# A change to a kernel

A Trainium2 kernel in raw Bass. Each change is traced through the code before it is run; then its result is given, and at the end why.

## The inputs

From the reference program:

~~~python
D_MODEL = 1024
BATCH = 1
SEQ = 1024
DEPTH = 1
D_PLE = 256
D_MIX = D_MODEL
ATTN_HEADS = 8
HEAD_DIM = 64
D_ATTN = ATTN_HEADS * HEAD_DIM
POOL_WINDOWS = (2, 4, 8, 16)
POOL_GROUPS = len(POOL_WINDOWS)
D_POOL = D_MIX - D_ATTN
POOL_CH = D_POOL // POOL_GROUPS
D_IN = 3 * D_ATTN + ATTN_HEADS + D_POOL
D_FF = int(math.ceil(8 * D_MODEL / 3 / 256) * 256)
Q_BLOCK = 128
RMS_EPS = 1e-6
DEPTH_2 = 2
CHUNK = 64
MEM_LEN = 256
MEM_HEADS = 4
MEM_W = MEM_HEADS * HEAD_DIM
MIX_W = D_MODEL
BR_W = MIX_W - MEM_W
A_HEADS = BR_W // HEAD_DIM
B_HEADS = BR_W // (2 * HEAD_DIM)
LORA_W = 64
LORA_A = 64
N_A = DEPTH_2 // 2
N_B = DEPTH_2 - N_A
A_SHIFT = 3 * BR_W + LORA_W + LORA_A
A_IN = A_SHIFT + BR_W + 2 * MEM_W
B_IN = 2 * BR_W + 2 * MEM_W
NORM_EPS = 1e-6
LNX_EPS = 64e-5
_drawn_inputs = setup_inputs
def setup_inputs(seed=0):
    out = dict(first_inputs(seed))
    for name, value in second_inputs(seed + 1).items():
        if name != "x":
            out[name + "_2"] = value
    return out
def setup_inputs(seed=0):
    import zlib
    import numpy as np
    out = dict(_drawn_inputs(seed))
    spreads = {}
    factors = {'mem_norm_2': 8.0,
     'a_w2_2': 8.398,
     'a_lnx_b_2': 13.529,
     'b_lam_k1_2': 4.654,
     'b_subln_2': 15.966,
     'a_a0_2': 6.11,
     'a_k_k_2': 6.032,
     'a_k_a_2': 4.831,
     'a_lnx_w_2': 4.992,
     'kv_norm_2': 3.589}
    for name, (base, spread) in spreads.items():
        noise = np.random.default_rng([zlib.crc32(name.encode()), seed]).standard_normal(out[name].shape)
        drawn = base * np.exp(spread * noise) if base else spread * noise
        out[name] = __import__('jax').numpy.asarray(drawn.astype(out[name].dtype))
    for name, factor in factors.items():
        out[name] = (out[name] * factor).astype(out[name].dtype)
    return out
~~~

## The kernel

This version passes the check below. Parts that the changes do not touch are left out, as marked.

~~~python
import itertools
import math
from contextlib import ExitStack
import numpy as np
import concourse.bass as bass
import concourse.mybir as mybir
F32 = mybir.dt.float32
F32R = mybir.dt.float32r
F16 = mybir.dt.float16
I32 = mybir.dt.int32
ALU = mybir.AluOpType
ACT = mybir.ActivationFunctionType
# ... lines 13 to 15 left out
S = 1024
KT = D // P
ST = S // P
# ... lines 19 to 33 left out
BT = BR // P
LORA = 64
LNX_EPS = 64e-5
CH = 64
# ... lines 38 to 50 left out
    def up(self, event, by=1):
        self.n += by
        assert not self.first or event not in self.table, event
        self.table[event] = self.n
        return self.sem, by
# ... lines 56 to 71 left out
    def up(self, event, by=1):
        return self.shared.up((self.name, event), by)
# ... lines 74 to 90 left out
def over_pairs(mask, n=BT):
    return mask.unsqueeze(1).broadcast_to((mask.shape[0], n, mask.shape[1]))
# ... lines 93 to 105 left out
        self.ps = ctx.enter_context(nc.psum_tensor("ps", [P, 8, HALF], F32))
# ... lines 107 to 113 left out
        self.ident, self.ones, self.block64 = self.const(P), self.const(P), self.const(P)
        self.n_vec = sum(n for _, n in VEC_ROWS)
        self.vecs = self.const(self.n_vec)
        self.vec, at = {}, 0
# ... lines 118 to 124 left out
        self.up, self.upi, self.eye = self.const(CH), self.const(CH), self.const(CH)
# ... lines 126 to 194 left out
    def __init__(self, k, one=False):
        super().__init__(k)
        self.one = one
# ... lines 198 to 259 left out
class Begin(Step):
# ... lines 261 to 269 left out
        at = 0
# ... lines 271 to 281 left out
    def pool(self, pool):
# ... lines 283 to 287 left out
        pool.affine_select(k.ident, k.ident, [[-1, P]], ALU.not_equal, 1.0, base=0,
                           channel_multiplier=1).then_inc(*s.made.up("ident"))
# ... lines 290 to 292 left out
class Vectors(Step):
# ... lines 294 to 296 left out
    def pe(self, pe):
        k, s, ps = self.k, self.s, self.k.ps
# ... lines 299 to 301 left out
        pe.transpose(ps[:, 3, P:2 * P], self.rows[:, 1, :], k.ident).then_inc(*s.turn.up("vecs"))
        k.free[3] = ("step_dve", "vecs")
    def dve(self, dve):
        k, s, ps = self.k, self.s, self.k.ps
# ... lines 306 to 309 left out
class Constants(Step):
    def __init__(self, k):
        super().__init__(k)
        at = k.R
        self.keep = k.at(at + 256, BR)
# ... lines 315 to 319 left out
    def pool(self, pool):
# ... lines 321 to 330 left out
        pool.memset(self.keep, 1.0).then_inc(*s.made.up("sets"))
# ... lines 332 to 339 left out
        pool.affine_select(self.keep[0:12], self.keep[0:12], [[1, BR]], ALU.is_ge, 0.0, base=0,
                           channel_multiplier=-64).then_inc(*s.made.up("keep"))
        pool.wait_ge(*s.made.at("keep"))
# ... lines 343 to 345 left out
    def dve(self, dve):
# ... lines 347 to 366 left out
        dve.tensor_copy(k.eye16, k.eye).then_inc(*s.step_dve.up("masks"))
# ... lines 368 to 373 left out
class Operand:
    def __init__(self, hi, lo, ready):
        self.hi, self.lo, self.ready, self.waited = hi, lo, ready, set()
    def wait(self, pe, s, q, h):
        if (q, h) not in self.waited:
            self.waited.add((q, h))
# ... lines 380 to 382 left out
    def __init__(self, k, i, row, dma, junk, hi, lo, col, n_cols=D):
        super().__init__(k)
        self.i, self.row, self.dma, self.junk, self.hi, self.lo = i, row, dma, junk, hi, lo
        self.n = n_cols // P
        self.ss, self.r = col[:, 0:1], col[:, 1:2]
        self.bank = 4 + 2 * (i % 2)
# ... lines 389 to 391 left out
        act.activation(self.junk, self.row, ACT.Square, accum_out=self.ss).then_inc(*s.row_sq.up(self.id))
# ... lines 393 to 401 left out
class TurnRow(Step):
    def __init__(self, k, row):
        super().__init__(k)
        self.row = row
    def pe(self, pe):
        k, s, row = self.k, self.s, self.row
        pe.wait_ge(*s.made.at("ident"))
# ... lines 409 to 417 left out
        self.row = row
# ... lines 419 to 421 left out
        s, row = self.s, self.row
# ... lines 423 to 425 left out
        s, row = self.s, self.row
# ... lines 427 to 431 left out
        self.acc, self.out, self.bank, self.width, self.summed = acc, out, bank, width, summed
# ... lines 433 to 446 left out
class SumSquares(Step):
    def __init__(self, k, tiles, acc, waits=()):
        super().__init__(k)
        self.tiles, self.acc, self.waits = tiles, acc, waits
# ... lines 451 to 464 left out
    def dve(self, dve):
        s = self.s
        for j in range(1, len(self.tiles)):
# ... lines 468 to 470 left out
            dve.tensor_tensor(self.acc, self.acc, self.turns[j][0], ALU.add).then_inc(*s.sq_added.up((self.id, j)))
class Weights:
    def __init__(self, k, src, nk, n, gain=None):
        self.k, self.s, self.src, self.nk, self.n, self.gain = k, k.s, src, nk, n, gain
        self.id = k.new_id()
        self.slot = self.before = self.last = None
        self.begun = False
    def place(self, slot, before):
        k, at = self.k, self.k.RING + slot * self.k.SLOT
        self.slot, self.before = slot, before
# ... lines 481 to 486 left out
class Load(Step):
# ... lines 488 to 490 left out
    def sp(self, sp):
# ... lines 492 to 494 left out
        sp.dma_start(w.raw, w.src).then_inc(*s[f"dma_w{w.slot}"].up(w.id, 16))
# ... lines 496 to 525 left out
        self.bank = k.next_bank()
# ... lines 527 to 531 left out
        self.bank = bank
# ... lines 533 to 563 left out
        self.bank = k.next_bank()
# ... lines 565 to 568 left out
        self.bank = bank
# ... lines 570 to 596 left out
    def __init__(self, k, of, units, act_later=False):
        super().__init__(k)
        self.of, self.at, self.weights, self.act_later = of, units, of.weights, act_later
# ... lines 600 to 663 left out
class EvictSquares(Evict):
# ... lines 665 to 684 left out
    def dve(self, dve, st):
        s = self.s
        n, buf, was = self.turns[st.id]
        if n:
# ... lines 689 to 691 left out
            dve.tensor_tensor(self.acc[st.h], self.acc[st.h], buf, ALU.add).then_inc(*s.sq_added.up((self.id, st.h, n)))
class EvictForget(Evict):
# ... lines 694 to 704 left out
    def dve(self, dve, st):
# ... lines 706 to 709 left out
        dve.tensor_scalar(self.dst[0:ATT_H, st.span], st.out[0:ATT_H], self.bias, None, ALU.add).then_inc(*s.copied_dve.up(st.id))
class EvictShift(Evict):
# ... lines 712 to 721 left out
    def dve(self, dve, st):
# ... lines 723 to 740 left out
        dve.scalar_tensor_tensor(self.dst(j)[:, st.span], dz, self.mu[:, j:j + 1], zt[:, 1:HALF + 1],
                                 ALU.mult, ALU.add).then_inc(*s.shifted.up(st.id))
# ... lines 743 to 745 left out
        self.bufs, self.r, self.rstd_ids, self.row = bufs, r, rstd_ids, row
# ... lines 747 to 769 left out
class EvictGate(EvictStore):
# ... lines 771 to 787 left out
    def pool(self, pool, st):
# ... lines 789 to 792 left out
        pool.tensor_tensor(self.buf(st), self.buf(st), self.gated, ALU.add).then_inc(*s.stage_gated.up(st.id))
# ... lines 794 to 800 left out
        self.of = of
# ... lines 802 to 807 left out
class EvictEmbedding(Evict):
# ... lines 809 to 825 left out
    def dve(self, dve, st):
# ... lines 827 to 832 left out
        dve.tensor_tensor(k.x[:, st.i, st.span], k.x[:, st.i, st.span], b, ALU.add).then_inc(*s.gated.up(st.id))
class Residual(Step):
# ... lines 835 to 845 left out
    def pool(self, pool):
        k, s, j, q = self.k, self.s, self.j, self.j - 2
        if self.y is not None and j < KT and not self.alone:
            pool.wait_ge(*s.y_scaled.at((self.key, j)))
            pool.tensor_tensor(k.x[:, j, self.span], k.x[:, j, self.span], self.y[:, j, self.span], ALU.add).then_inc(*s.x_added.up((self.key, j)))
# ... lines 851 to 868 left out
    def dve(self, dve):
# ... lines 870 to 875 left out
        if self.x_op and q >= 0:
# ... lines 877 to 880 left out
            if self.acc is not None and q:
# ... lines 882 to 884 left out
                dve.tensor_tensor(self.acc, self.acc, self.turns[q][0], ALU.add).then_inc(*s.sq_added.up((self.key, q)))
        if self.y is not None and j < KT and self.alone:
            dve.wait_ge(*s.y_scaled.at((self.key, j)))
            dve.tensor_tensor(k.x[:, j, self.span], k.x[:, j, self.span], self.y[:, j, self.span], ALU.add).then_inc(*s.x_added_dve.up((self.key, j)))
# ... lines 889 to 899 left out
        self.z, self.a, self.one, self.copied = z, a, one, copied
# ... lines 901 to 923 left out
class Pooling(Step):
    def __init__(self, k, u, sums, inv, pw, mix, copied):
        super().__init__(k)
        self.u, self.sums, self.inv, self.pw, self.mix, self.copied = u, sums, inv, pw, mix, copied
# ... lines 928 to 947 left out
    def group_dve(self, dve, g):
        s, u = self.s, self.u
        win, src = 2 << g, u[:, g, :]
# ... lines 951 to 953 left out
        while step < win:
            to = bufs[0]
            bufs.reverse()
            dve.tensor_tensor(to[:, LEAD:], cur[:, LEAD:], cur[:, LEAD - step:LEAD + S - step],
                              ALU.add).then_inc(*s.step_dve.up(("sum", g, step)))
# ... lines 959 to 964 left out
        dve.tensor_tensor(cur[:, first], cur[:, first], src[:, first], ALU.subtract).then_inc(*s.step_dve.up(("less", g)))
# ... lines 966 to 975 left out
        self.of, self.g = of, g
# ... lines 977 to 982 left out
        self.of, self.g, self.bank = of, g, 4 + 2 * (g % 2)
# ... lines 984 to 1002 left out
        self.tiles, self.r, self.rstd_id = tiles, r, rstd_id
# ... lines 1004 to 1009 left out
class MixSplit(Step):
    def __init__(self, k, key, j, q, h, src, op, factor, waits):
        super().__init__(k)
        self.q, self.key, self.j, self.h, self.src, self.op, self.factor, self.waits = q, key or self.id, j, h, src, op, factor, waits
# ... lines 1014 to 1016 left out
    def dve(self, dve):
        s, j, q, span = self.s, self.j, self.q, self.span
        if j is not None:
            for name, event in self.waits(j):
                dve.wait_ge(*s[name].at(event))
            if self.factor(j) is not None:
                dve.tensor_tensor(self.src[j][:, span], self.src[j][:, span], self.factor(j), ALU.mult).then_inc(*s.mixed.up((self.key, j)))
# ... lines 1024 to 1027 left out
    def act(self, act):
        s, j, span = self.s, self.j, self.span
        if j is not None:
# ... lines 1031 to 1035 left out
            act.copy(self.op.hi[j][:, span], self.src[j][:, span]).then_inc(*s.hi_of_x.up((self.key, j)))
# ... lines 1037 to 1042 left out
def mix_split(k, h, src, op, factor, waits, tiles=tuple(range(KT))):
    steps = [MixSplit(k, None, tiles[0], None, h, src, op, factor, waits)]
    for j, q in zip((*tiles[1:], None, None), (None, *tiles)):
        steps.append(MixSplit(k, steps[0].key, j, q, h, src, op, factor, waits))
# ... lines 1047 to 1085 left out
class Down(Step):
# ... lines 1087 to 1090 left out
        self.bank = 4 + self.id % 4
# ... lines 1092 to 1112 left out
    def dve(self, dve):
# ... lines 1114 to 1117 left out
        else:
            dve.wait_ge(*s.y_added.at((self.p - 1, self.o, self.h)))
            dve.tensor_tensor(y, y, self.out, ALU.add).then_inc(*s.y_added.up((self.p, self.o, self.h)))
# ... lines 1121 to 1145 left out
        self.rows, self.f, self.h, self.op, self.bank = rows, f, h, op, (2 * f + h) % 4
# ... lines 1147 to 1177 left out
        self.acc, self.h, self.bank, self.summed = acc, h, bank, summed
# ... lines 1179 to 1195 left out
class Dma(Step):
    def __init__(self, k, out, src, name, events=()):
        super().__init__(k)
        self.out, self.src, self.name, self.events = out, src, name, events
    def event(self):
        return self.name, self.id
    def sp(self, sp):
# ... lines 1203 to 1205 left out
        sp.dma_start(self.out, self.src).then_inc(*s[self.name].up(self.id, 16))
# ... lines 1207 to 1209 left out
        self.i, self.row, self.events, self.bank = i, rows[:, i % 4, :], events, 4 + 2 * (i % 2)
# ... lines 1211 to 1241 left out
class Attention:
    def __init__(self, k, n, q, keys, v, out, sc, pt, on, nkeys, bias, diff=False, out_banks=2, ready=lambda i, iq: ()):
        self.k, self.s, self.id = k, k.s, k.new_id()
        self.n, self.q, self.keys, self.v, self.out, self.nkeys, self.bias, self.diff = n, q, keys, v, out, nkeys, bias, diff
        self.out_banks, self.ready, self.waited = out_banks, ready, set()
        self.sc, self.pt, self.on = k.at(sc, 4, S), k.at(pt, 2, HALF), k.at(on, 2, P)
        self.heads = 1 if diff else 2
# ... lines 1249 to 1255 left out
    def steps(self, fill=lambda t, place: []):
        part = lambda kind, t, *more: [kind(self.k, self, *divmod(t, ST), *more)]
# ... lines 1258 to 1292 left out
        after = divmod(min(i * ST + iq + 1, self.n * ST - 1), ST)
# ... lines 1294 to 1311 left out
        self.of, self.i, self.iq = of, i, iq
class Scores(AttentionStep):
# ... lines 1314 to 1318 left out
    def pe(self, pe):
        k, s, of, i, iq = self.k, self.s, self.of, self.i, self.iq
        nk = of.nkeys(iq)
        for name, event in of.ready(i, iq):
            if (name, event) not in of.waited:
                of.waited.add((name, event))
# ... lines 1325 to 1338 left out
    def dve(self, dve):
        k, s, of, i, iq = self.k, self.s, self.of, self.i, self.iq
# ... lines 1341 to 1343 left out
        for h in range(2):
            s4 = of.stat(iq, h)
            dve.wait_ge(*s.scored.at((of.id, i, iq, h)))
            add, event = of.bias.bias(of, i, iq, h)
# ... lines 1348 to 1356 left out
        s, of, i, iq = self.s, self.of, self.i, self.iq
# ... lines 1358 to 1362 left out
class Normalise(AttentionStep):
    def dve(self, dve):
        k, s, of, i, iq = self.k, self.s, self.of, self.i, self.iq
# ... lines 1366 to 1371 left out
        if of.diff:
# ... lines 1373 to 1376 left out
            dve.scalar_tensor_tensor(of.sc[:, a, 0:nk], of.sc[:, b, 0:nk], s1[:, 0:1], of.sc[:, a, 0:nk],
                                     ALU.mult, ALU.add).then_inc(*s.combined.up((of.id, i, iq, 0)))
# ... lines 1379 to 1384 left out
        k, s, of, i, iq = self.k, self.s, self.of, self.i, self.iq
# ... lines 1386 to 1405 left out
        k, s, of = self.k, self.s, self.of
# ... lines 1407 to 1413 left out
        k, s, of = self.k, self.s, self.of
# ... lines 1415 to 1422 left out
        k, s, of, i, iq = self.k, self.s, self.of, self.i, self.iq
# ... lines 1424 to 1431 left out
class TurnOut(AttentionStep):
    def place(self):
        k, of = self.k, self.of
# ... lines 1435 to 1439 left out
    def pe(self, pe):
        k, s, of, i, iq = self.k, self.s, self.of, self.i, self.iq
        b, to = self.place()
# ... lines 1443 to 1445 left out
        pe.transpose(to, of.on[:, iq % 2, :], k.ident).then_inc(*s.turned_out.up((of.id, i, iq)))
        k.free[b] = ("out_copied", (of.id, i, iq))
    def act(self, act):
        k, s, of, i, iq = self.k, self.s, self.of, self.i, self.iq
        b, src = self.place()
        act.wait_ge(*s.turned_out.at((of.id, i, iq)))
        act.copy(of.out(i, iq), src).then_inc(*s.out_copied.up((of.id, i, iq)))
# ... lines 1453 to 1455 left out
        self.cb, self.bb = k.at(at, 2, S), [k.at(b, S) for b in bufs]
# ... lines 1457 to 1505 left out
class MemoryAttention:
# ... lines 1507 to 1512 left out
        self.on = k.at(at + 2048, 2, P)
# ... lines 1514 to 1518 left out
    def slots(self):
        kinds = (MemoryOut, 3), (MemoryValues, 2), (MemoryTurn, 1), (MemoryScores, 0)
# ... lines 1521 to 1526 left out
        self.of, self.t = of, t
        self.i, self.iq = divmod(t, ST)
    def pe(self, pe):
        k, s, of, t, iq = self.k, self.s, self.of, self.t, self.iq
# ... lines 1531 to 1546 left out
        k, s, of, t = self.k, self.s, self.of, self.t
# ... lines 1548 to 1551 left out
        k, s, of, t = self.k, self.s, self.of, self.t
# ... lines 1553 to 1559 left out
class MemoryTurn(Step):
    def __init__(self, k, of, t):
        super().__init__(k)
        self.of, self.t = of, t
    def pe(self, pe):
        k, s, of, t = self.k, self.s, self.of, self.t
        for h in range(2):
            pe.wait_ge(*s.exped.at(of.key(t, h)))
            k.bank_free(pe, 4 + h)
            for j in range(2):
                ins = pe.transpose(k.ps[:, 4 + h, j * P:(j + 1) * P], of.sc[:, 2 * (t % 2) + h, j * P:(j + 1) * P], k.ident)
# ... lines 1571 to 1573 left out
        k, s, of, t = self.k, self.s, self.of, self.t
# ... lines 1575 to 1579 left out
        k, s, of, t = self.k, self.s, self.of, self.t
# ... lines 1581 to 1588 left out
class MemoryValues(Step):
    def __init__(self, k, of, t):
        super().__init__(k)
        self.of, self.t = of, t
        self.i = t // ST
    def pe(self, pe):
        k, s, of, t, b = self.k, self.s, self.of, self.t, 6 + self.t % 2
# ... lines 1596 to 1598 left out
        for h in range(2):
            o = slice(self.i * P + 64 * h, self.i * P + 64 * h + 64)
# ... lines 1601 to 1605 left out
    def dve(self, dve):
        k, s, of, t, b = self.k, self.s, self.of, self.t, 6 + self.t % 2
# ... lines 1608 to 1611 left out
        for h in range(2):
            o = slice(64 * h, 64 * h + 64)
            ins = dve.tensor_scalar(of.on[:, t % 2, o], k.ps[:, b, o], of.stat(t, h)[:, 3:4], None, ALU.mult)
        ins.then_inc(*s.scaled_out.up(of.key(t)))
class MemoryOut(Step):
    def __init__(self, k, of, t):
        super().__init__(k)
        self.of, self.t = of, t
        self.i, self.iq = divmod(t, ST)
    def pe(self, pe):
        k, s, of, t, b = self.k, self.s, self.of, self.t, 6 + self.t % 2
        pe.wait_ge(*s.scaled_out.at(of.key(t)))
        pe.transpose(k.ps[:, b, P:2 * P], of.on[:, t % 2, :], k.ident).then_inc(*s.turned_out.up(of.key(t)))
    def act(self, act):
        k, s, of, t, b = self.k, self.s, self.of, self.t, 6 + self.t % 2
# ... lines 1627 to 1656 left out
class Rwkv(Step):
    def __init__(self, k, rkv, lora, rooms, kkn_at):
# ... lines 1659 to 1663 left out
        self.ar, self.ak = ([buf(*sh) for _ in range(2)] for sh in ((BT, 2, CH), (BT, 2 * CH)))
        lr = buf(2 * BT, 2 * CH)
        self.lr, self.rs12 = [lr[:, i * BT:(i + 1) * BT, :] for i in range(2)], lr.rearrange("p a b -> p (a b)")[:, 0:S]
# ... lines 1667 to 1673 left out
        self.bb, self.kb, self.vc = buf(), buf(), buf()
        self.vt, self.kt, self.bt, self.xt = ([buf() for _ in range(2)] for _ in range(4))
        self.z = [buf() for _ in range(2)]
        self.x16, self.xt16, self.w16 = ([buf(BT, CH, dtype=F16) for _ in range(2)] for _ in range(3))
        self.l16, self.r16 = buf(BT, CH, dtype=F16), self.w16
        self.levels16 = [buf(6, BT * CH, dtype=F16).rearrange("p l (a b) -> p l a b", a=BT) for _ in range(2)]
        self.rhs, self.g, self.st = buf(), buf(), buf()
# ... lines 1681 to 1683 left out
        self.m3 = over_pairs(k.at(k.up_col, 2 * CH), 3)
        self.arf = self.ar_e.rearrange("p a b c -> p a (b c)")
# ... lines 1686 to 1695 left out
    def bank(self, b, n=BT, w=CH):
        return self.k.ps[:, b, 0:n * w].rearrange("p (a b) -> p a b", a=n)
# ... lines 1698 to 1706 left out
    def run_parts(self, make):
        parts = {}
        for part, m in self.order():
            if (part, m) not in parts:
                parts[part, m] = make[part](m)
            next(parts[part, m])
        for (part, m), g in parts.items():
            assert next(g, None) is None, (part, m)
# ... lines 1715 to 1717 left out
        k, s, ps = self.k, self.s, self.k.ps
# ... lines 1719 to 1734 left out
        k, s, ps = self.k, self.s, self.k.ps
# ... lines 1736 to 1741 left out
        dve.tensor_scalar(self.half_of_k_a, k.vec["a_k_a_2"], 0.5, None, ALU.mult).then_inc(*s.step_dve.up("half_k_a"))
        dve.wait_ge(*s.step_dve.at("half_k_a"))
        dve.memset(self.st, 0.0).then_inc(*s.state.up(-1))
        self.run_parts(dict(L=lambda m: self.low_rank_dve(dve, m), E=lambda m: self.elementwise_dve(dve, m), P=lambda m: self.products_dve(dve, m),
                            I=lambda m: self.inverse_dve(dve, m), S=lambda m: self.state_dve(dve, m)))
    def pool(self, pool):
        self.run_parts(dict(L=lambda m: self.nothing(2), E=lambda m: self.elementwise_pool(pool, m), P=lambda m: self.products_pool(pool, m),
                            I=lambda m: self.nothing(13), S=lambda m: self.nothing(4)))
# ... lines 1750 to 1762 stand in the diff
        return self.s[name].at(event)
    def low_rank_pe(self, pe, m):
        k, s = self.k, self.s
        for half in range(2):
            pe.wait_ge(*self.freed(0))
            pe.wait_ge(*self.freed(1))
            for p in range(3):
                for dst, b, o in (("tw", 0, slice(0, LORA)), ("ta", 1, slice(LORA, P))):
                    q = 3 * half + p
                    ins = pe.matmul(self.bank(b, 3, 2 * CH)[:, p, :], self.wa2[o, q * P:(q + 1) * P],
                                    self.lora[o, m * CH:(m + 2) * CH], start=True, stop=True)
                    if p == 2:
                        ins.then_inc(*s.low_rank.up((dst, m, half)))
            k.free[0], k.free[1] = ("biased_tw", (m, half)), ("biased_ta", (m, half))
            yield
    def low_rank_dve(self, dve, m):
        k, s = self.k, self.s
        for half in range(2):
            pairs = slice(3 * half, 3 * half + 3)
            for dst, b, to, bias in (("tw", 0, self.tw, k.vec["a_w0_2"]), ("ta", 1, self.ta, k.vec["a_a0_2"])):
                dve.wait_ge(*s.low_rank.at((dst, m, half)))
                dve.tensor_tensor(to[:, pairs], self.bank(b, 3, 2 * CH), over_tokens(bias[:, pairs], 2 * CH),
                                  ALU.add).then_inc(*s["biased_" + dst].up((m, half)))
            yield
    def low_rank_act(self, act, m):
        s = self.s
        for half in range(2):
            pairs = slice(3 * half, 3 * half + 3)
            for dst, to in (("tw", self.tw), ("ta", self.ta)):
                act.wait_ge(*s["biased_" + dst].at((m, half)))
                self.k.act_set = None
                act.activation(to[:, pairs], to[:, pairs], ACT.Tanh, scale=0.5).then_inc(*s.tanh.up((dst, m, half)))
            yield
    def chunk(self, m):
        tok = slice(m * CH, (m + 1) * CH)
        return [part[:, :, tok] for part in self.rkv]
    def elementwise_pool(self, pool, m):
# ... lines 1800 to 1812 left out
        pool.tensor_tensor(self.kb, self.kp, self.pinv, ALU.mult).then_inc(*s.e_kb.up(m))
# ... lines 1814 to 1828 left out
    def elementwise_dve(self, dve, m):
        s = self.s
        rC, kC, vC = self.chunk(m)
        of_pair = slice((m % 2) * CH, (m % 2 + 1) * CH)
# ... lines 1833 to 1838 left out
        dve.tensor_scalar(self.ld, self.tw[:, :, of_pair], -0.5 * DECAY_C, -0.5 * DECAY_C, ALU.mult, ALU.add).then_inc(*s.step_dve.up(("ld", m)))
        dve.wait_ge(*s.step_dve.at(("ld", m)))
        dve.tensor_tensor_scan(self.run.rearrange(flat), self.reset.rearrange(flat), self.ld.rearrange(flat), 0.0,
                               ALU.mult, ALU.add).then_inc(*s.e_run.up(m))
        yield
        dve.wait_ge(*s.tanh.at(("ta", m - m % 2, 1)))
        dve.scalar_tensor_tensor(self.kp, rate, -1.0, self.half_k_a, ALU.add, ALU.mult).then_inc(*s.step_dve.up(("kp", m)))
        dve.wait_ge(*s.step_dve.at(("kp", m)))
        dve.scalar_tensor_tensor(self.kp, self.kp, 1.0, kC, ALU.add, ALU.mult).then_inc(*s.e_kp.up(m))
        dve.scalar_tensor_tensor(self.nb, rate, 1.0, kk, ALU.add, ALU.mult).then_inc(*s.e_nb.up(m))
# ... lines 1849 to 1857 left out
        dve.scalar_tensor_tensor(self.bb, self.nb, -0.5, self.pinv, ALU.mult, ALU.mult).then_inc(*s.e_bb.up(m))
# ... lines 1859 to 1868 left out
        pe.wait_ge(*self.freed(3))
        pe.wait_ge(*s.e_rk.at(m))
        pe.matmul(self.bank(3), k.block64, self.rk.rearrange("p a b -> p (a b)"), start=True, stop=True).then_inc(*s.e_sum.up(m))
        k.free[3] = ("bonus", m)
        yield
    def products_pe(self, pe, m):
        k, s = self.k, self.s
        pe.wait_ge(*s.e_ar.at(m))
# ... lines 1877 to 1895 stand in the diff
        k, s = self.k, self.s
        i = m % 2
        dve.wait_ge(*s.p_lr.at(m))
        if m > 1:
            dve.wait_ge(*s.s_y.at(m - 2))
        dve.tensor_tensor(self.lr[i][:, 0:3, :], self.bank(0, 3, 2 * CH), self.m3, ALU.mult)
        dve.tensor_tensor(self.lr[i][:, 3:6, :], self.bank(1, 3, 2 * CH), self.m3, ALU.mult).then_inc(*s.lr.up(m))
        dve.wait_ge(*s.inv_l.at(m))
        self.split_levels(dve, m, 0, 1)
        dve.wait_ge(*s.p_ak.at(m))
        dve.tensor_tensor(self.ak[i][:, 0:3, :], self.bank(2, 3, 2 * CH), self.m3, ALU.mult)
        dve.tensor_tensor(self.ak[i][:, 3:6, :], self.bank(3, 3, 2 * CH), self.m3, ALU.mult).then_inc(*s.ak.up(m))
# ... lines 1908 to 1917 left out
    def products_pool(self, pool, m):
# ... lines 1919 to 1925 left out
        pool.tensor_copy(self.ar[i], self.ar_e)
# ... lines 1927 to 1931 left out
    def products_act(self, act, m):
        s = self.s
        i = m % 2
        act.wait_ge(*s.lr.at(m))
        if m:
            act.wait_ge(*s.levels.at((m - 1, 1)))
        act.copy(self.l16, self.lr[i][:, :, 0:CH]).then_inc(*s.inv_l.up(m))
# ... lines 1939 to 1941 left out
        for n, dst in enumerate((self.vt[i], self.kt[i], self.bt[i])):
            act.wait_ge(*s.p_turn.at((m, n)))
            act.copy(dst, self.bank(n % 2)).then_inc(*s.turned_bkv.up((m, n)))
            yield
    def inverse_pe(self, pe, m):
        k, s, i = self.k, self.s, m % 2
        b, bt = 4 + 2 * i, 5 + 2 * i
        x16, xt16, w16, eyes = self.x16[i], self.xt16[i], self.w16[i], over_pairs(k.eye16)
# ... lines 1950 to 1956 stand in the diff
            if lev == 1:
# ... lines 1958 to 1981 stand in the diff
        k, s, i = self.k, self.s, m % 2
        b, eyes = 4 + 2 * i, over_pairs(k.eye16)
        if m > 1:
            dve.wait_ge(*s.i_fix.at(m - 2))
        dve.wait_ge(*s.levels.at((m, 0)))
        dve.tensor_tensor(self.xt16[i], self.levels16[i][:, 0], eyes, ALU.add).then_inc(*s.inv_xt0.up(m))
        dve.wait_ge(*s.i_x.at((m, 0)))
        dve.tensor_tensor(self.x16[i], self.bank(b), eyes, ALU.add).then_inc(*s.inv_x0.up(m))
        yield
        for lev in range(1, 6):
            dve.wait_ge(*s.i_w.at((m, lev)))
            dve.tensor_tensor(self.w16[i], self.bank(b), eyes, ALU.add).then_inc(*s.inv_w.up((m, lev)))
            yield
            yield
        dve.wait_ge(*s.i_rest.at(m))
        dve.tensor_tensor(self.r16[i], self.bank(b), self.z[i], ALU.subtract).then_inc(*s.inv_rest.up(m))
        yield
        yield
    def inverse_act(self, act, m):
        s, i = self.s, m % 2
        b, bt = 4 + 2 * i, 5 + 2 * i
        yield
        for lev in range(1, 6):
            yield
            act.wait_ge(*s.i_x.at((m, lev)))
            act.copy(self.z[i] if lev == 5 else self.x16[i], self.bank(b)).then_inc(*s.inv_x.up((m, lev)))
            act.wait_ge(*s.i_xt.at((m, lev)))
            act.copy(self.xt16[i], self.bank(bt)).then_inc(*s.inv_xt.up((m, lev)))
            yield
        yield
        act.wait_ge(*s.i_fix.at(m))
        if m > 1:
            act.wait_ge(*s.s_y.at(m - 2))
        act.copy(self.xt[i], self.bank(bt)).then_inc(*s.inv.up(m))
        yield
    def state_pe(self, pe, m):
        k, s = self.k, self.s
        i = m % 2
        pe.wait_ge(*s.turned_bkv.at((m, 2)))
        pe.wait_ge(*s.ak.at(m))
# ... lines 2022 to 2043 stand in the diff
    def state_act(self, act, m):
        s = self.s
        act.wait_ge(*s.s_rhs.at(m))
        act.copy(self.rhs, self.bank(0)).then_inc(*s.rhs.up(m))
        yield
        act.wait_ge(*s.s_g.at(m))
        act.copy(self.g, self.bank(1)).then_inc(*s.g.up(m))
        yield
# ... lines 2052 to 2055 left out
    def state_dve(self, dve, m):
# ... lines 2057 to 2060 left out
        dve.wait_ge(*s.s_add.at(m))
        dve.wait_ge(*s.s_y.at(m))
        dve.tensor_tensor(self.st, self.st, self.bank(2), ALU.add).then_inc(*s.state_added.up(m))
# ... lines 2064 to 2066 left out
class HeadNorm:
# ... lines 2068 to 2071 left out
    def begin(self, h, pairs):
        return HeadCentre(self, h, pairs)
    def end(self, h, pairs):
        return HeadScale(self, h, pairs)
    def done(self, h, p):
        return "step_dve", ("headed", h, p)
class NormStep(Step):
    def __init__(self, of, h, pairs):
        super().__init__(of.k)
        self.of, self.h, self.pairs = of, h, pairs
        self.span = slice(h * HALF, (h + 1) * HALF)
    def sq(self, p):
        return self.k.at(self.k.XH + p * S + self.h * HALF, HALF)
class HeadCentre(NormStep):
    def pe(self, pe):
        k, s, of, h = self.k, self.s, self.of, self.h
        for p in self.pairs:
# ... lines 2089 to 2092 left out
    def act(self, act):
        k, s, of, h = self.k, self.s, self.of, self.h
        k.functions(act, LN_EXP_SET)
        for p in self.pairs:
            act.wait_ge(*s.head_mean.at((h, p)))
            act.activation(self.sq(p), k.ps[:, of.banks[h][p], :], ACT.Square).then_inc(*s.head_sq.up((h, p)))
class HeadScale(NormStep):
    def pe(self, pe):
        k, s, of, h = self.k, self.s, self.of, self.h
        for p in self.pairs:
# ... lines 2103 to 2107 left out
    def act(self, act):
        k, s, of, h = self.k, self.s, self.of, self.h
        k.functions(act, LN_EXP_SET)
        for p in self.pairs:
            act.wait_ge(*s.head_var.at((h, p)))
            act.activation(self.sq(p), k.ps[:, of.var[h][p % 2], :], ACT.Ln, bias=k.lnx_eps).then_inc(*s.step_act.up(("head_ln", h, p)))
        for p in self.pairs:
            act.wait_ge(*s.step_act.at(("head_ln", h, p)))
            act.activation(self.sq(p), self.sq(p), ACT.Exp, scale=-0.5).then_inc(*s.head_rstd.up((h, p)))
    def dve(self, dve):
        k, s, of, h = self.k, self.s, self.of, self.h
        for p in self.pairs:
# ... lines 2120 to 2123 left out
        for p in self.pairs:
            y = of.y[:, p, self.span]
            dve.wait_ge(*s.step_dve.at(("head", h, p)))
            dve.scalar_tensor_tensor(y, y, k.vec["a_lnx_b_2"][:, p:p + 1], of.bonus[:, p, self.span],
                                     ALU.add, ALU.add).then_inc(*s.step_dve.up(("headed", h, p)))
class SubNorm:
# ... lines 2130 to 2132 left out
    def begin(self, h, pairs):
        return SubSquare(self, h, pairs)
    def end(self, h, pairs):
        return SubScale(self, h, pairs)
    def done(self, h, p):
        return "sub_done", (h, p)
class SubSquare(NormStep):
    def act(self, act):
        k, s, of, h = self.k, self.s, self.of, self.h
        k.functions(act, LN_EXP_SET)
        for p in self.pairs:
            act.activation(self.sq(p), of.mix[:, p, self.span], ACT.Square).then_inc(*s.sub_sq.up((h, p)))
    def dve(self, dve):
        k, s = self.k, self.s
        if (self.h, self.pairs[0]) == (0, 0):
            dve.tensor_scalar(self.of.sub, k.vec["b_subln_2"], 1.0 - LAM_INIT, None, ALU.mult).then_inc(*s.step_dve.up("sub"))
class SubScale(NormStep):
    def pe(self, pe):
        k, s, of, h = self.k, self.s, self.of, self.h
        for p in self.pairs:
# ... lines 2153 to 2157 left out
    def act(self, act):
        k, s, of, h = self.k, self.s, self.of, self.h
        k.functions(act, LN_EXP_SET)
        for p in self.pairs:
            act.wait_ge(*s.sub_sum.at((h, p)))
            act.activation(self.sq(p), k.ps[:, of.banks[h][p], :], ACT.Ln, bias=k.eps, scale=1.0 / P).then_inc(*s.step_act.up(("sub_ln", h, p)))
        for p in self.pairs:
            act.wait_ge(*s.step_act.at(("sub_ln", h, p)))
            act.activation(self.sq(p), self.sq(p), ACT.Exp, scale=-0.5).then_inc(*s.sub_rstd.up((h, p)))
    def dve(self, dve):
        s, of, h = self.s, self.of, self.h
        dve.wait_ge(*s.step_dve.at("sub"))
        for p in self.pairs:
# ... lines 2171 to 2183 left out
class Reset(Step):
# ... lines 2185 to 2187 left out
    def dve(self, dve):
        k, s = self.k, self.s
        dve.tensor_tensor(self.centre, k.ident, k.block64, ALU.subtract)
# ... lines 2191 to 2201 left out
class Lambda(Step):
# ... lines 2203 to 2217 left out
    def dve(self, dve):
        s, lam, e = self.s, self.lam, self.e
        dve.wait_ge(*s.dma_lam.at("k2"))
        for j in range(2):
            dve.tensor_tensor(lam[2 * j], lam[2 * j], lam[2 * j + 1], ALU.mult).then_inc(*s.step_dve.up(("lam", j)))
            dve.wait_ge(*s.step_dve.at(("lam", j)))
            dve.tensor_reduce(e[j], lam[2 * j], AX.X, ALU.add).then_inc(*s.step_dve.up(("lam_sum", j)))
# ... lines 2225 to 2245 left out
def columns(k, w, col, nk=KT, gain=None, n=P):
    return Weights(k, w.rearrange("(k p) n -> p k n", p=P)[:, :, col:col + n], nk, n, gain)
def token_pieces(k, w, col, n, gain=None):
    nk = 1024 // n
    src = w.rearrange("(k p) n -> p k n", p=P)[:, :, col:col + n]
# ... lines 2251 to 2263 left out
        for at, steps in extra:
# ... lines 2265 to 2284 left out
def mixer(k):
    A, F, X, V = k.A, k.F, k.X, k.vec
# ... lines 2287 to 2307 left out
    of = dict(zip(front(range(len(jobs))), main))
    sums = [[k.at(X + 4160, LEAD + S), k.at(X + 5200, LEAD + S)], [k.at(X + 6240, LEAD + S), k.at(F + 15360, LEAD + S)]]
# ... lines 2310 to 2334 left out
    yield from weave(vprods, (2, [mem[0]]), (3, [mem[1], TurnRow(k, mem[0])]), (4, [TurnRow(k, mem[1]), After(k, act=pooled, dve=pooled, pool=pooled)]),
                     (5, [SplitRow(k, mem[0])]), (6, [SplitRow(k, mem[1]), After(k, sp=turned, pool=turned), FirstBias(k, bias, att)]))
# ... lines 2337 to 2351 left out
    for layer in range(2):
        g, w, to = V["mem_norm_2"][:, layer * KT:(layer + 1) * KT], A["w_mem_kv_2"][layer], kv[layer]
# ... lines 2354 to 2373 left out
class TurnX(Step):
# ... lines 2375 to 2377 left out
    def pe(self, pe):
# ... lines 2379 to 2383 left out
        ins.then_inc(*s.turn.up(("xt", self.i)))
        k.free[self.bank], k.free[self.bank + 1] = ("xt_act", self.i), ("xt_dve", self.i)
    def act(self, act):
# ... lines 2387 to 2389 left out
        act.wait_ge(*s.turn.at(("xt", i)))
        act.copy(k.x[:, 0:4, i * P:(i + 1) * P], k.ps[:, self.bank, :].rearrange("p (a b) -> p a b", a=4)).then_inc(*s.xt_act.up(i))
    def dve(self, dve):
# ... lines 2393 to 2395 left out
        dve.wait_ge(*s.turn.at(("xt", i)))
# ... lines 2397 to 2409 left out
def feed_forward(k):
    A, F, V = k.A, k.F, k.vec
# ... lines 2412 to 2473 left out
def layer_a(k):
    A, F, X, V = k.A, k.F, k.X, k.vec
# ... lines 2476 to 2517 left out
def finish_layer(k, layer, stored, norm, fetch):
    A, F, X, V = k.A, k.F, k.X, k.vec
# ... lines 2520 to 2549 left out
def layer_b(k):
    A, F, X, V = k.A, k.F, k.X, k.vec
# ... lines 2552 to 2602 left out
def between(k, prods):
# ... lines 2604 to 2612 left out
    def fill(t, place):
        out = [Gated(k, st) for st in later.pop((t, place), ())]
        for st, group in itertools.groupby(table.get((t, place), ()), key=lambda unit: unit[0]):
            part = Part(k, st, [q for _, q in group], act_later=True)
# ... lines 2617 to 2695 left out
def kernel(**inputs):
# ... lines 2697 to 2702 left out
    for _ in range(2):
        nc = _bacc.Bacc("TRN2", target_bir_lowering=False, num_devices=1)
        A = {n: nc.dram_tensor(f"in_{n}", arrays[f"in_{n}"].shape, _mybir.dt.float32, kind="ExternalInput").ap()
# ... lines 2706 to 2710 left out
~~~

## The check

Each version is built for the chip and then run in the instruction-level simulator with its race detector on. The run must end, and the outputs must be finite and agree with the reference within bounds. A version can fail by a data race, a semaphore race, a deadlock, NaN or inf, wrong values, a read of memory that it has not written, or a refusal by the build. The simulator fills memory that was never written with NaN and refuses most reads of bytes that still belong to an earlier tile.

## Change 1, to the kernel above

~~~diff
--- before.py
+++ after.py
@@ -1750,13 +1750,21 @@
     def nothing(self, n):
         for _ in range(n):
             yield
-    def heads(self, pe, b, n, w, pairs, keep=False, onto=False):
-        for p in range(BT):
+    def part(self, ap, kind, p, h):
+        half, j = (h, p) if kind == "c" else (p % 2, p - p % 2 + h)
+        return ap[64 * half:64 * half + 64, j]
+    def heads(self, pe, b, n, w, kinds, pairs, keep=False, onto=False):
+        of, to = kinds
+        begun = set()
+        bank = self.k.ps[:, b:b + BT // n, 0:n * w].rearrange("p c (a b) -> p c a b", a=n)
+        for p, h in ((q + e, (e + f) % 2) for q in range(0, BT, 2) for f in range(2) for e in range(2)):
+            half, out = (h, p) if to == "c" else (p % 2, p - p % 2 + h)
             for j, (lhs, rhs) in enumerate(pairs):
-                for h in range(2):
-                    o = slice(64 * h, 64 * h + 64)
-                    ins = pe.matmul(self.bank(b + p // n, n, w)[o, p % n, :], lhs[o, p], rhs[o, p], start=(j == 0 and not onto and not (keep and p)),
-                                    stop=(j == len(pairs) - 1), skip_group_check=True)
+                kind = of[j] if len(of) > 1 else of
+                ins = pe.matmul(bank[64 * half:64 * half + 64, out // n, out % n, :], self.part(lhs, kind, p, h), self.part(rhs, kind, p, h),
+                                start=(j == 0 and not onto and not (keep and half in begun)),
+                                stop=(j == len(pairs) - 1), skip_group_check=True)
+            begun.add(half)
         return ins
     def freed(self, b):
         name, event = self.k.free[b]
@@ -1877,19 +1885,22 @@
         pe.wait_ge(*s.e_bb.at(m))
         pe.wait_ge(*self.freed(0))
         pe.wait_ge(*self.freed(1))
-        self.heads(pe, 0, 3, 2 * CH, [(self.bb, self.arf)]).then_inc(*s.p_lr.up(m))
+        self.heads(pe, 0, 3, 2 * CH, ("c", "t"), [(self.bb, self.arf)]).then_inc(*s.p_lr.up(m))
         k.free[0] = k.free[1] = ("lr", m)
         pe.wait_ge(*s.e_kb.at(m))
         pe.wait_ge(*self.freed(2))
         pe.wait_ge(*self.freed(3))
-        self.heads(pe, 2, 3, 2 * CH, [(self.kb, self.arf)]).then_inc(*s.p_ak.up(m))
+        self.heads(pe, 2, 3, 2 * CH, ("c", "t"), [(self.kb, self.arf)]).then_inc(*s.p_ak.up(m))
         k.free[2] = k.free[3] = ("ak", m)
         yield
         for n, src in enumerate((self.vc, self.kb, self.bb)):
             if n == 0:
                 pe.wait_ge(*s.e_vc.at(m))
             pe.wait_ge(*self.freed(n % 2))
-            self.heads(pe, n % 2, BT, CH, [(src, over_pairs(k.eye))]).then_inc(*s.p_turn.up((m, n)))
+            for q in range(0, BT, 2):
+                ins = pe.transpose(self.bank(n % 2)[:, q:q + 2, :].rearrange("p a b -> p (a b)"),
+                                   src[:, q:q + 2, :].rearrange("p a b -> p (a b)"), k.ident)
+            ins.then_inc(*s.p_turn.up((m, n)))
             k.free[n % 2] = ("turned_bkv", (m, n))
             yield
     def products_dve(self, dve, m):
@@ -1950,7 +1961,7 @@
         level = [self.levels16[i][:, j] for j in range(6)]
         pe.wait_ge(*s.levels.at((m, 0)))
         pe.wait_ge(*self.freed(b))
-        self.heads(pe, b, BT, CH, [(level[0], eyes)]).then_inc(*s.i_x.up((m, 0)))
+        self.heads(pe, b, BT, CH, ("t", "t"), [(level[0], eyes)]).then_inc(*s.i_x.up((m, 0)))
         k.free[b] = ("inv_x0", m)
         yield
         for lev in range(1, 6):
@@ -1958,24 +1969,24 @@
                 pe.wait_ge(*s.levels.at((m, 1)))
             pe.wait_ge(*(s.inv_x.at((m, lev - 1)) if lev > 1 else s.inv_x0.at(m)))
             pe.wait_ge(*self.freed(b))
-            self.heads(pe, b, BT, CH, [(level[lev], x16)]).then_inc(*s.i_w.up((m, lev)))
+            self.heads(pe, b, BT, CH, ("t", "t"), [(level[lev], x16)]).then_inc(*s.i_w.up((m, lev)))
             k.free[b] = ("inv_w", (m, lev))
             yield
             pe.wait_ge(*self.freed(bt))
             pe.wait_ge(*s.inv_w.at((m, lev)))
             pe.wait_ge(*(s.inv_xt.at((m, lev - 1)) if lev > 1 else s.inv_xt0.at(m)))
-            self.heads(pe, b, BT, CH, [(xt16, w16)]).then_inc(*s.i_x.up((m, lev)))
-            self.heads(pe, bt, BT, CH, [(w16, xt16)], keep=lev == 5).then_inc(*s.i_xt.up((m, lev)))
+            self.heads(pe, b, BT, CH, ("t", "t"), [(xt16, w16)]).then_inc(*s.i_x.up((m, lev)))
+            self.heads(pe, bt, BT, CH, ("t", "t"), [(w16, xt16)], keep=lev == 5).then_inc(*s.i_xt.up((m, lev)))
             k.free[b], k.free[bt] = ("inv_x", (m, lev)), ("inv_xt", (m, lev))
             yield
         pe.wait_ge(*self.freed(b))
         pe.wait_ge(*s.inv_x.at((m, 5)))
-        self.heads(pe, b, BT, CH, [(self.lr[i][:, :, 0:CH], self.z[i]), (eyes, eyes)]).then_inc(*s.i_rest.up(m))
+        self.heads(pe, b, BT, CH, ("t", "t"), [(self.lr[i][:, :, 0:CH], self.z[i]), (eyes, eyes)]).then_inc(*s.i_rest.up(m))
         k.free[b] = ("inv_rest", m)
         yield
         pe.wait_ge(*s.inv_xt.at((m, 5)))
         pe.wait_ge(*s.inv_rest.at(m))
-        self.heads(pe, bt, BT, CH, [(self.r16[i], xt16)], onto=True).then_inc(*s.i_fix.up(m))
+        self.heads(pe, bt, BT, CH, ("t", "t"), [(self.r16[i], xt16)], onto=True).then_inc(*s.i_fix.up(m))
         k.free[bt] = ("inv", m)
         yield
     def inverse_dve(self, dve, m):
@@ -2022,22 +2033,22 @@
         pe.wait_ge(*s.ar_copied.at(m))
         pe.wait_ge(*s.state.at(m - 1))
         pe.wait_ge(*self.freed(0))
-        self.heads(pe, 0, BT, CH, [(self.ar[i][:, :, 0, :], self.st), (self.ak[i][:, :, 0:CH], self.vt[i])]).then_inc(*s.s_rhs.up(m))
+        self.heads(pe, 0, BT, CH, ("ct", "t"), [(self.ar[i][:, :, 0, :], self.st), (self.ak[i][:, :, 0:CH], self.vt[i])]).then_inc(*s.s_rhs.up(m))
         k.free[0] = ("rhs", m)
         yield
         pe.wait_ge(*s.inv.at(m))
         pe.wait_ge(*s.rhs.at(m))
         pe.wait_ge(*self.freed(1))
-        self.heads(pe, 1, BT, CH, [(self.xt[i], self.rhs)]).then_inc(*s.s_g.up(m))
+        self.heads(pe, 1, BT, CH, ("t", "t"), [(self.xt[i], self.rhs)]).then_inc(*s.s_g.up(m))
         k.free[1] = ("g", m)
         yield
         pe.wait_ge(*s.g.at(m))
         pe.wait_ge(*self.freed(2))
         pe.wait_ge(*self.freed(3))
-        self.heads(pe, 2, BT, CH, [(self.kt[i], self.vt[i]), (self.bt[i], self.g)]).then_inc(*s.s_add.up(m))
+        self.heads(pe, 2, BT, CH, ("t", "c"), [(self.kt[i], self.vt[i]), (self.bt[i], self.g)]).then_inc(*s.s_add.up(m))
         k.free[2] = ("state_added", m)
         yield
-        self.heads(pe, 3, BT, CH, [(self.st, self.ar[i][:, :, 1, :]), (self.vt[i], self.ak[i][:, :, CH:2 * CH]),
+        self.heads(pe, 3, BT, CH, ("ctt", "c"), [(self.st, self.ar[i][:, :, 1, :]), (self.vt[i], self.ak[i][:, :, CH:2 * CH]),
                                    (self.g, self.lr[i][:, :, CH:2 * CH])]).then_inc(*s.s_y.up(m))
         k.free[3] = ("y", m)
         yield
~~~

### Trace

1. Hunks, in order.
- `part` and `heads`: two layouts. "c" puts head h of pair p at partitions 64h, slot p. "t" puts it at partitions 64·(p%2), slot p − p%2 + h. New loop order, a multi-bank PSUM view, and a `start` flag from `begun`.
- `products_pe`, banks 0–1 and 2–3: operands "c", outputs "t".
- `products_pe` turns: identity matmuls become three `pe.transpose` of 128×128 into bank n%2, with `p_turn` on the last.
- `inverse_pe`, banks 4+2i and 5+2i: all "t" to "t".
- `state_pe`, banks 0–3: kinds "ct"→"t", "t"→"t", "t"→"c", "ctt"→"c".

2. Shapes. BR = 768 and P = 128 give BT = 6. For n=3, w=128 the view is banks b, b+1, columns 0:384. For n=6, w=64 it is `ps[:, b:b+1, 0:384]`. `out` runs 0..5, so `out // n` is 0 or 1 for n=3 and 0 for n=6. All indices stay inside the banks that `freed` guards.

3. Loop order. For q=0, (f,e) = (0,0),(0,1),(1,0),(1,1) gives (p,h) = (0,0),(1,1),(0,1),(1,0). Each q covers four heads, twelve in all. Under "t": (0,0)→half 0, slot 0; (1,1)→half 1, slot 1; (0,1)→half 0, slot 1; (1,0)→half 1, slot 0. Under "c": (0,0)→half 0; (1,1)→half 1; (0,1)→half 1; (1,0)→half 0. Both maps are one to one. For q=4: (5,1)→half 1, slot 5; (5,0)→half 1, slot 4.

4. Does the transpose produce "t"? The input `src[:, q:q+2, :]` has partition 64h+c and column 64a+t for pair q+a. The output has partition 64a+t and column 64h+c, so slot q+h. With p = q+a, the half is p%2 and the slot is p − p%2 + h, which matches `part`. The old identity matmul also gave token by channel. `vc`, `kb`, `bb` come from `buf()` without the F16 dtype, so the transpose is 4-byte with the fp32 `k.ident`, as in `TurnOut`. The `(a b)` merge needs adjacent slots; `elementwise_dve` flattens `ld` and `run` in the same way, though `buf` and their allocation are left out. Each transpose overwrites its 128 columns, and `act.copy(dst, self.bank(n % 2))` waits on `p_turn`. The Trainium skill (PSUM) states that matmuls complete in program order, so one increment suffices.

5. Layouts along the chain. `bb`, `kb`, `arf`, `ar`, `st` are "c". `lr`, `ak` come out "t". The mask `m3` is broadcast over slots. The old code already applied it at both partition halves, so it is the same for every head. `levels16`, `x16`, `xt16`, `w16`, `z`, `r16`, `xt` follow `lr` elementwise or through "t"→"t", and `eyes` is valid in either half. `split_levels` is left out.
- `s_rhs`: (ar, st) "c", (ak, vt) "t", out "t", so `rhs` is "t".
- `s_g`: (xt, rhs) "t", so `g` is "t".
- `s_add`: (kt, vt), (bt, g) "t", out "c", added to the "c" `st`.
- `s_y`: (st, ar) "c", (vt, ak), (g, lr) "t", out "c".
`kind = of[j] if len(of) > 1 else of` picks these correctly, and lhs and rhs always start on the same partition.

6. Written-bits in ordinary groups. The old order interleaved h inside j; the new one finishes every j of a head before the next head's `start`. A `start` clears the bits of bank × two quadrants, but earlier groups there are complete and their data stays. No open group loses its bits.

7. `keep` and `onto`. At lev 5, (0,0) starts half 0, (1,1) starts half 1, and `half in begun` removes `start` from the other ten. They find clear bits, overwrite and set them. `begun.add(half)` comes after the single j. `i_fix` with `onto=True` then adds everywhere; only ScalarE reads bank bt in between, which leaves the bits alone. The sum is right in all twelve places.

8. Row tile against column tile. The row tile is the operands' start partition, the column tile is the output's. In the old code both were `o`: row tile 0 wrote only partitions 0–63 and row tile 64 only 64–127. Two row tiles never met in one bank × quadrant. Does this still hold? For "t"→"t" it does, since half is p%2 on both sides. For the transposes the whole array is used.

9. `p_lr`, "c"→"t", banks 0–1. The four matmuls of q=0:
- (0,0): row 0, out partitions 0–63, bank 0, slot 0.
- (1,1): row 64, out 64–127, bank 0, slot 1.
- (0,1): row 64, out 0–63, bank 0, slot 1.
- (1,0): row 0, out 64–127, bank 0, slot 0.
The first and third write bank 0, quadrants 0–1, from different row tiles, with one matmul between them and no semaphore. The second and fourth do the same on quadrants 2–3. q=4 repeats this in bank 1 (slots 4, 5), and `p_ak` in banks 2–3.

10. Does queue order close it? The Trainium skill (TensorE) states that matmuls on distinct tiles run concurrently, starting about 4 ns apart; in-order completion does not keep them from overlapping. The Trainium skill (PSUM) states that different row tiles cannot access one bank at once, that software must synchronise them, and that two such writes into one bank × quadrant raise the collision error. `heads` holds no `wait_ge` and increments only on its last instruction. The tiles are (0,0), (64,64), (64,0), (0,64), all distinct, so nothing holds the third back. The suspicion stays open: an unordered pair of PSUM writes.

11. `state_pe` has the tighter case. In `s_rhs`, (p,h) = (0,1): j=0 is "c", row 64; j=1 is "t", row 0; both write bank 0, half 0, slot 1, back to back, accumulating on the same bytes. `s_y` does likewise at (0,1): row 64, then row 0, into half 1. `s_add` writes half 0 from (0,0) row 0 and (1,0) row 64. `skip_group_check=True` was already there and adds no ordering.

12. Semaphores. Every event (`p_lr`, `p_ak`, `p_turn`, `i_*`, `s_*`) is still raised once, in the same place; no wait or `yield` is removed, and `k.free` is unchanged. SBUF use is the same. Neither deadlock nor a semaphore race arises from the diff.

13. Weighing. Layouts, accumulation flags and waits trace as correct, so the arithmetic would agree if matmuls ran one at a time. The fault found is structural and present on every chunk: different row tiles writing one bank × quadrant with only queue order between them. It is met first at `p_lr` of chunk 0 in bank 0, and again in `s_rhs` and `s_y`. The forecast is a PSUM bank conflict reported as a data race; a pass is the next likeliest outcome, if queue order is accepted for these pairs.

Verdict before the run: it fails with a data race (chance of passing: 42 in 100).

### Result

The version failed with a data race.

~~~text
PsumBankConflict: PSUM bank conflict (core 0): PE WRITE(ps) and the earlier PE WRITE(ps) both use PSUM bank 0, partitions 0-31, and nothing orders them: the earlier instruction is PE instruction #7542 and engine PE is only synchronized with PE instructions through #7540. PSUM collision: two Tensor Engine matmuls from different row tiles (stationary operands at SBUF partitions 0 and 64, tiling mode 64x64) write the same PSUM bank quadrant (partitions 0-63 and 0-63) without ordering. The PE array runs different row tiles of one tiling mode concurrently; on trn2 this is NRT error 1004 (PSUM_COLLISION) at 4 or more fp32 columns per matmul and silently wrong sums at 1-2 columns.
Prior Instruction I-9696 :  PE Matmult wait:S[s_biased_ta]>=2 out=[dt.float32@ps_set:[[4096, 64], [1, 128]]] in=[dt.float32@sb_49_set+15104:[[53200, 64], [1, 128]], dt.float32@sb_49_set+25984:[[53200, 64], [1, 64]]] start_tensor_calc=True stop_tensor_calc=True tile_size=(64, 64) tile_position=(0, 0) 
Current Instruction I-9698 :  PE Matmult out=[dt.float32@ps_set+128:[[4096, 64], [1, 128]]] in=[dt.float32@sb_49_set+3419904:[[53200, 64], [1, 128]], dt.float32@sb_49_set+3430784:[[53200, 64], [1, 64]]] start_tensor_calc=True stop_tensor_calc=True tile_size=(64, 64) tile_position=(64, 0) 
~~~

## Trying a fix

Step 9 found it, with steps 10 and 11. I-9696 (#7542, tile position (0, 0)) is its first matmul of `p_lr`; I-9698 (tile position (64, 0)) is its third. Both write bank 0, partitions 0-63, while PE is synchronized only through #7540.

~~~diff
--- before.py
+++ after.py
@@ -1754,16 +1754,24 @@
         half, j = (h, p) if kind == "c" else (p % 2, p - p % 2 + h)
         return ap[64 * half:64 * half + 64, j]
-    def heads(self, pe, b, n, w, kinds, pairs, keep=False, onto=False):
+    def heads(self, pe, b, n, w, kinds, pairs, keep=False, onto=False, mid=None):
         of, to = kinds
-        begun = set()
+        of = of if len(of) > 1 else of * len(pairs)
+        begun, parted = set(), False
+        crossed = lambda u: of[u[2]] != to and u[1] != u[0] % 2
+        units = [(q + e, (e + f) % 2, j) for q in range(0, BT, 2) for f in range(2) for e in range(2) for j in range(len(pairs))]
         bank = self.k.ps[:, b:b + BT // n, 0:n * w].rearrange("p c (a b) -> p c a b", a=n)
-        for p, h in ((q + e, (e + f) % 2) for q in range(0, BT, 2) for f in range(2) for e in range(2)):
+        for unit in sorted(units, key=crossed):
+            p, h, j = unit
+            if crossed(unit) and not parted:
+                parted = True
+                name, m = mid
+                ins.then_inc(*self.s[name].up(("half", m)))
+                pe.wait_ge(*self.s[name].at(("half", m)))
             half, out = (h, p) if to == "c" else (p % 2, p - p % 2 + h)
-            for j, (lhs, rhs) in enumerate(pairs):
-                kind = of[j] if len(of) > 1 else of
-                ins = pe.matmul(bank[64 * half:64 * half + 64, out // n, out % n, :], self.part(lhs, kind, p, h), self.part(rhs, kind, p, h),
-                                start=(j == 0 and not onto and not (keep and half in begun)),
-                                stop=(j == len(pairs) - 1), skip_group_check=True)
-            begun.add(half)
+            lhs, rhs = pairs[j]
+            ins = pe.matmul(bank[64 * half:64 * half + 64, out // n, out % n, :], self.part(lhs, of[j], p, h), self.part(rhs, of[j], p, h),
+                            start=(j == 0 and not onto and not ((keep or mid) and (out // n, half) in begun)),
+                            stop=(j == len(pairs) - 1), skip_group_check=True)
+            begun.add((out // n, half))
         return ins
     def freed(self, b):
@@ -1886,10 +1894,10 @@
         pe.wait_ge(*self.freed(0))
         pe.wait_ge(*self.freed(1))
-        self.heads(pe, 0, 3, 2 * CH, ("c", "t"), [(self.bb, self.arf)]).then_inc(*s.p_lr.up(m))
+        self.heads(pe, 0, 3, 2 * CH, ("c", "t"), [(self.bb, self.arf)], mid=("p_lr", m)).then_inc(*s.p_lr.up(m))
         k.free[0] = k.free[1] = ("lr", m)
         pe.wait_ge(*s.e_kb.at(m))
         pe.wait_ge(*self.freed(2))
         pe.wait_ge(*self.freed(3))
-        self.heads(pe, 2, 3, 2 * CH, ("c", "t"), [(self.kb, self.arf)]).then_inc(*s.p_ak.up(m))
+        self.heads(pe, 2, 3, 2 * CH, ("c", "t"), [(self.kb, self.arf)], mid=("p_ak", m)).then_inc(*s.p_ak.up(m))
         k.free[2] = k.free[3] = ("ak", m)
         yield
@@ -2034,5 +2042,6 @@
         pe.wait_ge(*s.state.at(m - 1))
         pe.wait_ge(*self.freed(0))
-        self.heads(pe, 0, BT, CH, ("ct", "t"), [(self.ar[i][:, :, 0, :], self.st), (self.ak[i][:, :, 0:CH], self.vt[i])]).then_inc(*s.s_rhs.up(m))
+        self.heads(pe, 0, BT, CH, ("tc", "t"), [(self.ak[i][:, :, 0:CH], self.vt[i]), (self.ar[i][:, :, 0, :], self.st)],
+                   mid=("s_rhs", m)).then_inc(*s.s_rhs.up(m))
         k.free[0] = ("rhs", m)
         yield
@@ -2046,9 +2055,9 @@
         pe.wait_ge(*self.freed(2))
         pe.wait_ge(*self.freed(3))
-        self.heads(pe, 2, BT, CH, ("t", "c"), [(self.kt[i], self.vt[i]), (self.bt[i], self.g)]).then_inc(*s.s_add.up(m))
+        self.heads(pe, 2, BT, CH, ("t", "c"), [(self.kt[i], self.vt[i]), (self.bt[i], self.g)], mid=("s_add", m)).then_inc(*s.s_add.up(m))
         k.free[2] = ("state_added", m)
         yield
         self.heads(pe, 3, BT, CH, ("ctt", "c"), [(self.st, self.ar[i][:, :, 1, :]), (self.vt[i], self.ak[i][:, :, CH:2 * CH]),
-                                   (self.g, self.lr[i][:, :, CH:2 * CH])]).then_inc(*s.s_y.up(m))
+                                   (self.g, self.lr[i][:, :, CH:2 * CH])], mid=("s_y", m)).then_inc(*s.s_y.up(m))
         k.free[3] = ("y", m)
         yield
~~~

Each mixed call first issues the matmuls whose row tile equals the output half, waits on their last increment, then issues the crossed ones; neither phase puts two row tiles in one half. Groups now stay open across the wait, so only the first matmul of each bank and half keeps `start`. The extra `half` event doubles five counts. Main risks: left-out semaphore bookkeeping, or a layout fault in left-out `split_levels` or state code that the conflict hid. Chance of passing: 77 in 100.

The patched version passed the check.

The run confirms that one wait between the two phases orders the row tiles, and that the layouts and the shared `start` give right values in the simulator; the patched version was not run on a chip. This is a cure and keeps the layouts and transposes. It gives up the overlap of straight and crossed matmuls that the order within each `q` allowed. The waits outside `p_lr` were not tested alone. The groups that stay open across the wait are those of `s_rhs` and `s_y`; in `p_lr`, `p_ak` and `s_add` each group lies whole in one phase.

## Why change 1 failed

Rule, from the message: matmuls from different row tiles of one tiling mode run concurrently and must not write one bank × quadrant with only queue order between them.

Before the change, one slice `o` chose the partitions of both operands and of the output, so each row tile owned its two quadrants.

A chip would be harmed: the message gives error 1004 at 4 or more fp32 columns, and the colliding matmuls write 64 or 128.

The trace in hindsight. Steps 9 and 10 decided it and hold. The result settles the doubt of step 13: queue order is not accepted between row tiles of one tiling mode that write one bank × quadrant. The patched version's pass bears out the layouts of steps 4 and 5 and the `keep` and `onto` sums of step 7. The conflicts of step 11 were never reported by a run, since the check stopped earlier and the patch parted all five calls at once. Step 4 rested on the left-out `buf` for dtype and slot adjacency, step 5 on the left-out mask construction and `split_levels`, and "met first" in step 13 on the left-out `order()`.

To carry over. When a change to tiled matmuls lets more than one row tile write the same output partitions, list (row tile, bank, quadrant) for each matmul and the waits that order it after earlier ones. Two row tiles on one bank × quadrant with only queue order between them can collide even at disjoint columns.
